# A change to a kernel

A Trainium2 kernel in raw Bass. Each change is traced through the code before it is run; then its result is given, and at the end why.

## The inputs

From the reference program:

~~~python
D_MODEL = 1024
BATCH = 1
SEQ = 512
DEPTH = 2
CHUNK = 64
LEFT_CHUNKS = 8
BAND = LEFT_CHUNKS + 1
N_HEADS = 16
HEAD_DIM = D_MODEL // N_HEADS
D_ATT = N_HEADS * HEAD_DIM
REL_CLIP = 128
N_REL = 2 * REL_CLIP + 1
D_RNN = ((4 * D_MODEL // 3 + 127) // 128) * 128
RNN_BLOCKS = 16
RNN_BLOCK_DIM = D_RNN // RNN_BLOCKS
CONV_WIDTH = 4
LRU_C = 8.0
D_FF = ((8 * D_MODEL // 3 + 127) // 128) * 128
EPS = 1e-6
IN_SPLITS = (D_RNN, 2 * D_RNN, 2 * D_RNN + D_ATT, 2 * D_RNN + 2 * D_ATT,
             2 * D_RNN + 3 * D_ATT, 2 * D_RNN + 3 * D_ATT + D_MODEL)
D_IN = 2 * D_RNN + 3 * D_ATT + 2 * D_MODEL
kernel_name = "hybrid_rglru_chunkattn_macaron"
_drawn_inputs = setup_inputs
def setup_inputs(seed: int = 0) -> dict:
    key = jax.random.key(seed)
    ks = jax.random.split(key, 32)
    nrm = lambda k, shape, scale: jax.random.normal(k, shape, jnp.float32) * scale
    gain = lambda k, shape: 1.0 + 0.02 * jax.random.normal(k, shape, jnp.float32)
    u = jax.random.uniform(ks[9], (DEPTH, D_RNN), jnp.float32, minval=0.9, maxval=0.999)
    a0 = u ** (1.0 / LRU_C)
    return {
        "x": nrm(ks[0], (BATCH, SEQ, D_MODEL), 1.0),
        "norm_ffn1": gain(ks[1], (DEPTH, D_MODEL)),
        "ffn1_w_gate": nrm(ks[2], (DEPTH, D_MODEL, D_FF), D_MODEL ** -0.5),
        "ffn1_w_up": nrm(ks[3], (DEPTH, D_MODEL, D_FF), D_MODEL ** -0.5),
        "ffn1_w_down": nrm(ks[4], (DEPTH, D_FF, D_MODEL), D_FF ** -0.5),
        "norm_mix": gain(ks[5], (DEPTH, D_MODEL)),
        "w_in": nrm(ks[6], (DEPTH, D_MODEL, D_IN), D_MODEL ** -0.5),
        "gate_bias": nrm(ks[7], (DEPTH, 2 * D_MODEL), 0.01),
        "conv_w": nrm(ks[8], (DEPTH, CONV_WIDTH, D_RNN), CONV_WIDTH ** -0.5),
        "conv_b": nrm(ks[10], (DEPTH, D_RNN), 0.01),
        "rg_w_a": nrm(ks[11], (DEPTH, RNN_BLOCKS, RNN_BLOCK_DIM, RNN_BLOCK_DIM), RNN_BLOCK_DIM ** -0.5),
        "rg_b_a": nrm(ks[12], (DEPTH, D_RNN), 0.01),
        "rg_w_x": nrm(ks[13], (DEPTH, RNN_BLOCKS, RNN_BLOCK_DIM, RNN_BLOCK_DIM), RNN_BLOCK_DIM ** -0.5),
        "rg_b_x": nrm(ks[14], (DEPTH, D_RNN), 0.01),
        "rg_lambda": jnp.log(a0) - jnp.log1p(-a0),
        "w_up_a": nrm(ks[15], (DEPTH, D_RNN, D_MODEL), D_RNN ** -0.5),
        "q_gain": gain(ks[16], (DEPTH, HEAD_DIM)),
        "k_gain": gain(ks[17], (DEPTH, HEAD_DIM)),
        "rel_table": nrm(ks[18], (DEPTH, N_HEADS, N_REL), 0.1),
        "w_up_b": nrm(ks[19], (DEPTH, D_ATT, D_MODEL), D_ATT ** -0.5),
        "w_out": nrm(ks[20], (DEPTH, D_MODEL, D_MODEL), D_MODEL ** -0.5),
        "norm_ffn2": gain(ks[21], (DEPTH, D_MODEL)),
        "ffn2_w_gate": nrm(ks[22], (DEPTH, D_MODEL, D_FF), D_MODEL ** -0.5),
        "ffn2_w_up": nrm(ks[23], (DEPTH, D_MODEL, D_FF), D_MODEL ** -0.5),
        "ffn2_w_down": nrm(ks[24], (DEPTH, D_FF, D_MODEL), D_FF ** -0.5),
    }
def setup_inputs(seed=0):
    import zlib
    import numpy as np
    out = dict(_drawn_inputs(seed))
    spreads = {}
    factors = {'norm_ffn1': 4.392,
     'norm_mix': 5.79,
     'gate_bias': 8.0,
     'rg_b_a': 23.293,
     'rg_b_x': 8.0,
     'q_gain': 8.0,
     'k_gain': 8.0,
     'rel_table': 7.362,
     'norm_ffn2': 4.984,
     'conv_b': 3.129}
    for name, (base, spread) in spreads.items():
        noise = np.random.default_rng([zlib.crc32(name.encode()), seed]).standard_normal(out[name].shape)
        drawn = base * np.exp(spread * noise) if base else spread * noise
        out[name] = __import__('jax').numpy.asarray(drawn.astype(out[name].dtype))
    for name, factor in factors.items():
        out[name] = (out[name] * factor).astype(out[name].dtype)
    return out
~~~

## The kernel

This version passes the check below. Parts that the changes do not touch are left out, as marked.

~~~python
from contextlib import ExitStack
import numpy as np
import concourse.bass as bass
from concourse import mybir
F32, F32R = mybir.dt.float32, mybir.dt.float32r
ACT, ALU = mybir.ActivationFunctionType, mybir.AluOpType
P = 128
D, S, DEPTH = 1024, 512, 2
HEADS, HD, CHUNK = 16, 64, 64
REL_CLIP, CONV, LRU_C, EPS = 128, 4, 8.0, 1e-6
RNN = ((4 * D // 3 + P - 1) // P) * P
RB = RNN // 16
FF = ((8 * D // 3 + P - 1) // P) * P
KD, KR, KF, KS = D // P, RNN // P, FF // P, S // P
PAIR = 2 * P
TURNS = FF // PAIR
SLOTS, AHEAD = 4, 3
CW = 4 * PAIR
XR0, YR0, Q0 = 0, RNN, 2 * RNN
K0, V0, G0 = Q0 + D, Q0 + 2 * D, Q0 + 3 * D
BANDS = [(m, g, k) for m in range(KR) for g in range(2) for k in (m - 1, m, m + 1) if 0 <= k < KR]
BPC = CW // P
RG_CHUNKS = -(-len(BANDS) // BPC)
G8 = [(0, 4), (4, 8)]
G22 = [(0, 4), (4, 8), (8, 12), (12, 16), (16, 20), (20, 22)]
G11A = [(0, 4), (4, 8), (8, 11)]
G11B = [(0, 3), (3, 6), (6, 9), (9, 11)]
UP_A = [G11A, G11A, G11B, G11B]
XR_CHUNKS = (KR // 2) * len(G8) + 1
FFN_CHUNKS = TURNS * 4 + (KD // 2) * len(G22)
MIX_CHUNKS = 2 * XR_CHUNKS + RG_CHUNKS + sum(map(len, UP_A)) + 2 * KD + 2 * KD + KD + KD + KD
CHUNKS = 2 * FFN_CHUNKS + MIX_CHUNKS
BEFORE_ATTENTION = FFN_CHUNKS + MIX_CHUNKS - 3 * KD
PAR, NPAR = {}, 0
# ... lines 35 to 38 left out
RELW = 2 * REL_CLIP + 1
RELPAD = 3 * P - 1
RELROW = 5 * P
LINE = 512
SMALL_END = 200
TURNED = [(0, KS * P, (0,)), (KS * P, KS * P, (1, 3)), (2 * KS * P, 2 * P, (2,))]
LATE, EARLY = (3, 2), (1, 0)
BANDS_HELD = 3
HALF_LN2 = 0.5 * float(np.log(2.0))
TINY = 1e-37
PER_TURN = {"hi_made": 4, "lo_made": 4, "chunk_begun": 4, "for_dve": 4, "silu_made": 2, "to_split": 2,
            "split_hi": 2, "split_lo": 2,
            **{f"bank_read{b}": 1 for b in range(4)}, **{f"raw_loaded{s}": 16 for s in range(SLOTS)}}
PER_LAYER = {
    "hi_made": CHUNKS, "lo_made": CHUNKS, "chunk_begun": CHUNKS, "for_act": 57, "for_dve": 147,
    "silu_made": 4 * TURNS,
    "square_made": 3 * KD + 2 * KD, "square_used": 3 * KD + 2 * KD, "rstd_made": 3,
    "to_split": 3 * KD + 4 * TURNS + KR + KD, "split_hi": 106, "split_lo": 98,
    "conv_begun": KR, "gated": KR, "tanh_made": KR, "logs_made": KR, "diff_made": KR, "drive_made": KR,
    "conv_step": 2 * KR, "scan_step": 2 * KR, "soft_step": 18, "lam_exp": 1, "decay_made": 1,
    "gelu_made": KR, "qk_made": 2 * KD, "qk_rstd": 2 * KD, "band_masked": 1,
    "scored": HEADS * KS, "exp_made": HEADS * KS, "inv_made": HEADS, "late_prob": HEADS * 2, "early_prob": HEADS * 2,
    "turned0": KD * 3, "turned1": KD * 3, "heads_out": KD, "gb_made": KD, "gb_act": KD,
    "bank_read0": 47, "bank_read1": 46, "bank_read2": 55, "bank_read3": 55,
    "bank_read4": 48, "bank_read5": 46, "bank_read6": 27, "bank_read7": 27,
    **{f"raw_loaded{s}": 16 * CHUNKS // SLOTS for s in range(SLOTS)},
    **{f"band_loaded{n}": 32 * len(range(n, HEADS, BANDS_HELD)) for n in range(BANDS_HELD)}, "par_loaded": 16}
class Count:
    def __init__(self, start):
        self.n, self.loops = start, {}
# ... lines 69 to 74 left out
    def __init__(self, sems, starts):
        self.names = {id(s): n for n, s in sems.items()}
        self.all = {n: Count(starts.get(n, 0)) for n in sems}
        self.open = {}
    def step(self, sem, by=1):
        self.all[self.names[id(sem)]].n += by
    def made(self, sem, by=1):
        self.step(sem, by)
        return by
    def now(self, sem, back=0):
        self.step(sem, -back)
        v = self.all[self.names[id(sem)]].value()
        self.step(sem, back)
        return v
    def next(self, sem, by=1):
        self.step(sem, by)
        return self.now(sem)
    def enter(self, kind, table, reg, first=0):
        self.open[kind] = (table, first, {n: c.n for n, c in self.all.items()})
        for n, c in self.all.items():
            c.loops[kind] = (reg, table.get(n, 0))
            c.n -= first * table.get(n, 0)
    def leave(self, kind, passes):
        table, first, before = self.open.pop(kind)
        for n, c in self.all.items():
            per = table.get(n, 0)
            made = c.n + first * per - before[n]
            assert made in (0, per), (kind, n, made, per)
            c.n = before[n] + made * (passes - first)
            del c.loops[kind]
def trunk(nc, x_in, w_gate1, w_up1, w_down1, w_in, rg_band, w_up_a, w_up_b, w_out, w_gate2, w_up2, w_down2,
          params, rel_rev, first_gain, out):
    rel_rows = nc.dram_tensor("rel_rows", (DEPTH * HEADS, RELROW), F32)
    rel_band = nc.dram_tensor("rel_band", (DEPTH * HEADS, P, S), F32)
    ctx = ExitStack()
    with ctx:
        def sb(name, shape, dt=F32):
            return ctx.enter_context(nc.sbuf_tensor(name, shape, dt))
        def sem(name):
            return ctx.enter_context(nc.semaphore(name))
        line_up = sb("line_up", [P, (LINE - (16384 + 4 * 32) % LINE) % LINE // 4])
        ident, ones, ones_head = sb("ident", [P, P]), sb("ones", [P, P]), sb("ones_head", [P, P])
# ... lines 117 to 122 left out
        next_gain = sb("next_gain", [P, KD])
        line_up_wide = sb("line_up_wide", [P, SMALL_END])
        x = sb("x", [P, KD, S])
        h_hi, h_lo = sb("h_hi", [P, KD, S], F32R), sb("h_lo", [P, KD, S], F32R)
        raw = sb("raw", [P, SLOTS, CW])
        whi, wlo = sb("whi", [P, SLOTS, CW], F32R), sb("wlo", [P, SLOTS, CW], F32R)
        tmp = sb("tmp", [P, 2, S])
        square = sb("square", [P, 2, S])
        rstd = square[:, 0, :]
        def views(*parts):
            made = []
            with ExitStack() as scope:
                for n, (name, shape, dt) in enumerate(parts):
                    made.append(scope.enter_context(nc.sbuf_tensor(name, shape, dt)))
            return made
        R = KR * S
        act_hi, act_lo, gate, _ = views(("act_hi", [P, KF, S], F32R), ("act_lo", [P, KF, S], F32R),
                                        ("gate", [P, 2, S], F32), ("pad_f", [P, 2048 - 8], F32))
        u, u_hi, u_lo, r = views(("u", [P, KR, S], F32), ("u_hi", [P, KR, S], F32R), ("u_lo", [P, KR, S], F32R),
                                 ("r", [P, KR, S], F32))
        _, scan, y = views(("pad_a", [P, R], F32), ("scan", [P, KR, S], F32), ("y", [P, KR, S], F32))
        ya_hi, _, ya_lo = views(("ya_hi", [P, KR, S], F32R), ("pad_b", [P, 2 * R], F32), ("ya_lo", [P, KR, S], F32R))
        TRI, N = P * (KS * (KS + 1) // 2), KD * S
# ... lines 146 to 149 left out
        o_hi, o_lo = views(("o_hi", [P, KD, S], F32R), ("o_lo", [P, KD, S], F32R))
        _, m_hi, m_lo = views(("pad_h", [P, 4 * N], F32), ("m_hi", [P, KD, S], F32R), ("m_lo", [P, KD, S], F32R))
        x_tok, rel_t = views(("x_tok", [P, KS, D], F32), ("rel_t", [DEPTH * HEADS, RELROW], F32))
        y_tok, = views(("y_tok", [P, KS, D], F32))
        prob = [p0, p1]
        qk = [q, k]
        pt = [[pt0[:, at:at + width] for at, width, _ in TURNED],
              [square[:, 0, :], square[:, 1, :], pt1_tail[:, :]]]
        bias_of = [tmp[:, 0, :], tmp[:, 1, :], band2[:, :]]
        ps = ctx.enter_context(nc.psum_tensor("ps", [P, 8, S], F32))
        hi_made, lo_made, chunk_begun = sem("hi_made"), sem("lo_made"), sem("chunk_begun")
        raw_loaded = [sem(f"raw_loaded{s}") for s in range(SLOTS)]
        for_act, for_dve = sem("for_act"), sem("for_dve")
        bank_read = [sem(f"bank_read{b}") for b in range(8)]
        silu_made = sem("silu_made")
        square_made, square_used, rstd_made = sem("square_made"), sem("square_used"), sem("rstd_made")
        to_split, split_hi, split_lo = sem("to_split"), sem("split_hi"), sem("split_lo")
        conv_begun, conv_step, gated, tanh_made = sem("conv_begun"), sem("conv_step"), sem("gated"), sem("tanh_made")
        logs_made, diff_made, drive_made = sem("logs_made"), sem("diff_made"), sem("drive_made")
        scan_step, soft_step = sem("scan_step"), sem("soft_step")
        lam_exp, decay_made = sem("lam_exp"), sem("decay_made")
        gelu_made, qk_made, qk_rstd = sem("gelu_made"), sem("qk_made"), sem("qk_rstd")
        scored, exp_made, inv_made = sem("scored"), sem("exp_made"), sem("inv_made")
        late_prob, early_prob = sem("late_prob"), sem("early_prob")
        turned, heads_out = [sem(f"turned{e}") for e in range(2)], sem("heads_out")
        gb_made, gb_act = sem("gb_made"), sem("gb_act")
        band_masked = sem("band_masked")
        band_loaded = [sem(f"band_loaded{n}") for n in range(BANDS_HELD)]
        par_loaded = sem("par_loaded")
# ... lines 179 to 196 left out
        rel_loaded, rel_padded, rel_stored, consts_made = (
            sem("rel_loaded"), sem("rel_padded"), sem("rel_stored"), sem("consts_made"))
        out_made, out_stored = [sem(f"out_made{h}") for h in range(2)], sem("out_stored")
        STARTS = {"lo_made": SLOTS}
        def counts(**starts):
            return Counts(counted, {**STARTS, **starts})
        def mix_bank(n):
            return 2 + n % 6
        XR_T, RG_T, YR_T, G_T, UA_T, QK_T = np.cumsum([0, KR, 2 * KR, KR, KD, KD]).tolist()
        V_BANKS = [2, 3, 4, 5, 6, 7, 4, 5]
        UB_T, OUT_T = 0, KD
        def score_bank(e, i):
            return 2 * e + i % 2
        TURN_BANK, OUT_BANK, GB_BANK = (4, 5), 6, 7
        block = ctx.enter_context(nc.Block())
        @block.sync
        def _(sp):
            C = counts(lo_made=0)
            place = [0]
            def load(src, shape):
                s = place[0] % SLOTS
                place[0] += 1
                sp.wait_ge(lo_made, C.next(lo_made))
                n = int(np.prod(shape))
                dst = raw[:, s, 0:n].rearrange("p (a b) -> p a b", a=shape[0]) if len(shape) == 2 else raw[:, s, 0:n]
                sp.dma_start(dst, src).then_inc(raw_loaded[s], 16)
            def rows(w, kt):
                return w.rearrange("l (k p) n -> p (l k) n", p=P)
            def pairs(w, kt, l, col, n_pairs, groups):
                v_ = rows(w, kt)
                for j in range(n_pairs):
                    for a, b in (groups[j] if isinstance(groups[0], list) else groups):
                        load(v_[:, bass.ds(l * kt + a, b - a), col + j * PAIR:col + (j + 1) * PAIR], (b - a, PAIR))
            def ffn(w_gate, w_up, w_down, l):
                g_, u_ = rows(w_gate, KD), rows(w_up, KD)
                with sp.Fori(0, TURNS) as i:
                    C.enter("turn", PER_TURN, i)
                    for w in (g_, u_):
                        for a, b in G8:
                            load(w[:, bass.ds(l * KD + a, 4), bass.ds(i * PAIR, PAIR)], (4, PAIR))
                    C.leave("turn", TURNS)
                pairs(w_down, KF, l, 0, KD // 2, G22)
            x_t = x_in.rearrange("b (t p) d -> p (b t) d", p=P)
            for n in range(KS):
                sp.dma_start(x_tok[:, n, :], x_t[:, n, :]).then_inc(x_loaded[n], 16)
            sp.dma_start(next_gain[:, :], first_gain).then_inc(gain_loaded, 16)
            sp.dma_start(rel_t[:, RELPAD:RELPAD + RELW], rel_rev).then_inc(rel_loaded, 16)
            with sp.Fori(0, DEPTH) as l:
                C.enter("layer", PER_LAYER, l)
                sp.wait_ge(par_free, l + 1)
                sp.dma_start(par[:, :].rearrange("p (a n) -> p a n", a=1),
                             params.rearrange("l p n -> p l n")[:, bass.ds(l, 1), :]).then_inc(par_loaded, 16)
                ffn(w_gate1, w_up1, w_down1, l)
                win = rows(w_in, KD)
# ... lines 251 to 289 left out
                        load(up_b[:, bass.ds(l * KD + a, b - a), j * PAIR:(j + 1) * PAIR], (b - a, PAIR))
                pairs(w_out, KD, l, 0, KD // 2, G8)
                ffn(w_gate2, w_up2, w_down2, l)
                C.leave("layer", DEPTH)
            for _ in range(AHEAD):
                load(rows(w_up_b, KD)[:, 0:4, 0:PAIR], (4, PAIR))
            out_t = out.rearrange("b (t p) d -> p (b t) d", p=P)
            for t in range(KS):
                for half in range(2):
                    sp.wait_ge(out_made[half], t + 1)
                    at = slice(half * S, (half + 1) * S)
                    sp.dma_start(out_t[:, t, at], y_tok[:, t, at]).then_inc(out_stored, 16)
            sp.wait_ge(out_stored, 2 * KS * 16)
        @block.gpsimd
        def _(pool):
            C = counts()
            nc.gpsimd.memset(soft[:, 0, :], 0.0).then_inc(chunk_begun, AHEAD)
            nc.gpsimd.memset(soft[:, 1, :], 0.0).then_inc(square_used, 2)
            nc.gpsimd.memset(soft[:, 2, :], 0.0).then_inc(par_free, 1)
            nc.gpsimd.memset(ident[:, :], 0.0).then_inc(consts_made, 1)
            nc.gpsimd.memset(ones[:, :], 1.0).then_inc(lo_made, SLOTS)
            nc.gpsimd.memset(ones_head[:, :], 0.0).then_inc(consts_made, 1)
            pool.wait_ge(consts_made, 2)
            nc.gpsimd.affine_select(out=ident[:, :], in_=ident[:, :], compare_op=ALU.not_equal, fill=1.0, base=0,
                                    pattern=[[-1, P]], channel_multiplier=1).then_inc(consts_made, 1)
            nc.gpsimd.memset(ones_head[0:HD, 0:HD], 1.0).then_inc(consts_made, 1)
            pool.wait_ge(consts_made, 4)
            nc.gpsimd.memset(ones_head[HD:P, HD:P], 1.0).then_inc(consts_made, 1)
            pool.wait_ge(consts_made, 5)
            def lo(c, s):
                pool.wait_ge(hi_made, c + 1)
                nc.gpsimd.tensor_tensor(wlo[:, s, :], raw[:, s, :], whi[:, s, :].bitcast(F32), ALU.subtract
                                        ).then_inc(lo_made, 1)
            for c in range(AHEAD):
                lo(c, c)
            with pool.Fori(0, DEPTH) as l:
                C.enter("layer", PER_LAYER, l)
                with pool.Fori(0, BEFORE_ATTENTION // SLOTS - 1) as n:
                    for s in range(SLOTS):
                        lo(l * CHUNKS + n * SLOTS + (AHEAD + s), (AHEAD + s) % SLOTS)
                def ring(c):
                    lo(l * CHUNKS + BEFORE_ATTENTION + c, (BEFORE_ATTENTION + c) % SLOTS)
                ring(-1)
                ring(0)
                ring(1)
                ring(2)
                for t in range(KD):
                    ring(AHEAD + t)
                with pool.Fori(0, (CHUNKS - BEFORE_ATTENTION - KD) // SLOTS) as n:
                    for s in range(SLOTS):
                        lo(l * CHUNKS + n * SLOTS + (BEFORE_ATTENTION + KD + AHEAD + s), (AHEAD + s) % SLOTS)
                C.leave("layer", DEPTH)
        @block.scalar
        def _(act):
            C = counts()
            place = [0]
            def ring(n=1):
                for _ in range(n):
                    s = place[0] % SLOTS
                    place[0] += 1
                    act.wait_ge(chunk_begun, C.next(chunk_begun))
                    act.wait_ge(raw_loaded[s], C.next(raw_loaded[s], 16))
                    nc.scalar.activation(whi[:, s, :], raw[:, s, :], ACT.Copy).then_inc(hi_made, C.made(hi_made))
            def col(name, j=0):
                return par[:, PAR[name] + j:PAR[name] + j + 1]
            def read(b, dst, func, **how):
                act.wait_ge(for_act, C.next(for_act))
                nc.scalar.activation(dst, ps[:, b, :], func, **how).then_inc(bank_read[b], C.made(bank_read[b]))
            def hi_of(dst, src):
                act.wait_ge(to_split, C.next(to_split))
                nc.scalar.activation(dst, src, ACT.Copy).then_inc(split_hi, C.made(split_hi))
            def squared(t, src):
                act.wait_ge(square_used, C.next(square_used))
                nc.scalar.activation(square[:, t % 2, :], src, ACT.Square).then_inc(square_made, C.made(square_made))
            def summed(ahead):
                C.step(square_used, ahead)
                act.wait_ge(square_used, C.now(square_used))
                C.step(square_used, -ahead)
            def rstd_from(b):
                act.preload_act_table_set("natural_log_exp_and_others")
                summed(2)
                nc.scalar.activation(rstd, ps[:, b, :], ACT.Ln, scale=1.0 / D, bias=EPS
                                     ).then_inc(bank_read[b], C.made(bank_read[b]))
                act.wait_ge(bank_read[b], C.now(bank_read[b]))
                nc.scalar.activation(rstd, rstd, ACT.Exp, scale=-0.5).then_inc(rstd_made, C.made(rstd_made))
            def renewed(t, b, to_ffn):
                C.step(bank_read[b])
                if to_ffn:
                    hi_of(h_hi[:, t, :], tmp[:, t % 2, :])
                else:
                    act.wait_ge(bank_read[b], C.now(bank_read[b]))
                if to_ffn or t < KD - 2:
                    squared(t, x[:, t, :])
                else:
                    C.step(square_used)
                    nc.scalar.activation(tmp[:, t % 2, :], x[:, t, :], ACT.Square
                                         ).then_inc(square_made, C.made(square_made))
            def ffn(to_ffn):
                with act.Fori(0, TURNS) as i:
                    C.enter("turn", PER_TURN, i)
                    ring(2)
                    for m in range(2):
                        C.step(bank_read[m])
                        act.wait_ge(bank_read[m], C.now(bank_read[m]))
                        nc.scalar.activation(gate[:, m, :], gate[:, m, :], ACT.Silu
                                             ).then_inc(silu_made, C.made(silu_made))
                    ring(2)
                    for m in range(2):
                        C.step(bank_read[2 + m])
                        hi_of(act_hi[:, :, :].rearrange("p k s -> p (k s)")[:, bass.ds((i * 2 + m) * S, S)],
                              tmp[:, m, :])
                    C.leave("turn", TURNS)
                for j in range(KD // 2):
                    ring(len(G22))
                    for t in (2 * j, 2 * j + 1):
                        renewed(t, 4 + t % 4, to_ffn)
            for t in range(KD + 1):
                if t < KD:
                    act.wait_ge(for_act, C.next(for_act))
                    nc.scalar.activation(x[:, t, :], ps[:, t, :], ACT.Copy
                                         ).then_inc(bank_read[t], C.made(bank_read[t]))
# ... lines 411 to 418 left out
            act.wait_ge(rel_stored, 16)
            act.dma_start(rel_band[:, :, :], bass.AP(rel_rows, P - 1, [[RELROW, DEPTH * HEADS], [-1, P], [1, S]])
                          ).then_inc(rel_stored, 16)
            with act.Fori(0, DEPTH) as l:
                C.enter("layer", PER_LAYER, l)
                C.step(par_loaded, 16)
                rstd_from(4)
                C.step(soft_step, 2)
                act.wait_ge(soft_step, C.now(soft_step))
                nc.scalar.activation(soft[:, 1, :], soft[:, 1, :], ACT.Exp, scale=-1.0
                                     ).then_inc(lam_exp, C.made(lam_exp))
                C.step(soft_step, 16)
                ffn(False)
# ... lines 432 to 440 left out
                def conv_hi(t):
                    act.wait_ge(bank_read[mix_bank(XR_T + t)], C.now(bank_read[mix_bank(XR_T + t)]))
                    nc.scalar.activation(u_hi[:, t, :], u[:, t, :], ACT.Copy).then_inc(split_hi, C.made(split_hi))
# ... lines 444 to 577 left out
                        ring(2)
                    renewed(t, mix_bank(OUT_T + t), True)
                rstd_from(4)
                ffn(True)
                C.leave("layer", DEPTH)
            for t in range(KS):
                act.wait_ge(for_act, C.next(for_act))
                nc.scalar.activation(y_tok[:, t, 0:S], ps[:, 2 * t, :], ACT.Copy).then_inc(out_made[0], 1)
        @block.vector
        def _(dve):
            C = counts(square_used=2)
            def col(name, j=0):
                return par[:, PAR[name] + j:PAR[name] + j + 1]
            def lo_of(dst, src, hi):
                dve.wait_ge(split_hi, C.next(split_hi))
                nc.vector.tensor_tensor(dst, src, hi.bitcast(F32), ALU.subtract).then_inc(split_lo, C.made(split_lo))
            def added(t):
                dve.wait_ge(square_made, C.next(square_made, 2 if t == 1 else 1))
# ... lines 596 to 605 left out
            def renewed(t, gain, first=False):
                if t >= 2 or not first:
                    dve.wait_ge(split_lo, C.now(split_lo))
                nc.vector.tensor_scalar(tmp[:, t % 2, :], x[:, t, :], gain, None, ALU.mult
                                        ).then_inc(to_split, C.made(to_split))
                if t >= 1:
                    lo_of(h_lo[:, t - 1, :], tmp[:, (t - 1) % 2, :], h_hi[:, t - 1, :])
                if t >= 2:
                    added(t - 1)
                if t == KD - 1:
                    lo_of(h_lo[:, t, :], tmp[:, t % 2, :], h_hi[:, t, :])
                    C.step(square_made)
                    C.step(square_used, 2)
            def norm(name):
                C.step(bank_read[0])
                dve.wait_ge(rstd_made, C.next(rstd_made))
                def scaled(t):
                    nc.vector.scalar_tensor_tensor(tmp[:, t % 2, :], x[:, t, :], col(name, t), rstd, ALU.mult,
                                                   ALU.mult).then_inc(to_split, C.made(to_split))
                scaled(0)
                scaled(1)
                for t in range(KD):
                    lo_of(h_lo[:, t, :], tmp[:, t % 2, :], h_hi[:, t, :])
                    if t + 2 < KD:
                        dve.wait_ge(split_lo, C.now(split_lo))
                        scaled(t + 2)
            def ffn(to_ffn):
                with dve.Fori(0, TURNS) as i:
                    C.enter("turn", PER_TURN, i)
                    for m in range(2):
                        dve.wait_ge(for_dve, C.next(for_dve))
                        nc.vector.tensor_tensor(gate[:, m, :], ps[:, m, :], rstd, ALU.mult
                                                ).then_inc(bank_read[m], C.made(bank_read[m]))
                    for m in range(2):
                        dve.wait_ge(split_lo, C.now(split_lo, 1 - m))
                        dve.wait_ge(for_dve, C.next(for_dve))
                        nc.vector.tensor_tensor(tmp[:, m, :], ps[:, 2 + m, :], rstd, ALU.mult
                                                ).then_inc(bank_read[2 + m], C.made(bank_read[2 + m]))
                    for m in range(2):
                        dve.wait_ge(silu_made, C.next(silu_made))
                        dve.wait_ge(bank_read[2 + m], C.now(bank_read[2 + m]))
                        nc.vector.tensor_tensor(tmp[:, m, :], tmp[:, m, :], gate[:, m, :], ALU.mult
                                                ).then_inc(to_split, C.made(to_split))
                    for m in range(2):
                        at = bass.ds((i * 2 + m) * S, S)
                        lo_of(act_lo[:, :, :].rearrange("p k s -> p (k s)")[:, at], tmp[:, m, :],
                              act_hi[:, :, :].rearrange("p k s -> p (k s)")[:, at])
                    C.leave("turn", TURNS)
                for t in range(KD):
                    dve.wait_ge(for_dve, C.next(for_dve))
                    nc.vector.scalar_tensor_tensor(x[:, t, :], ps[:, 4 + t % 4, :], 0.5, x[:, t, :], ALU.mult, ALU.add
                                                   ).then_inc(bank_read[4 + t % 4], C.made(bank_read[4 + t % 4]))
                    if to_ffn:
                        dve.wait_ge(bank_read[4 + t % 4], C.now(bank_read[4 + t % 4]))
                        renewed(t, next_gain[:, t:t + 1])
                    else:
                        squares_behind(t)
# ... lines 663 to 668 left out
                C.step(bank_read[t])
                dve.wait_ge(bank_read[t], C.now(bank_read[t]))
                renewed(t, next_gain[:, t:t + 1], True)
            with dve.Fori(0, DEPTH) as l:
                C.enter("layer", PER_LAYER, l)
                dve.wait_ge(par_loaded, C.next(par_loaded, 16))
                lam = par[:, PAR["lam"]:PAR["lam"] + KR]
                neg, z, c, e = (soft[:, n, :] for n in range(4))
                nc.vector.tensor_scalar(neg, lam, -1.0, None, ALU.mult).then_inc(soft_step, C.made(soft_step))
                dve.wait_ge(soft_step, C.now(soft_step))
                nc.vector.tensor_tensor(z, neg, lam, ALU.max).then_inc(soft_step, C.made(soft_step))
                C.step(bank_read[4])
                dve.wait_ge(rstd_made, C.next(rstd_made))
# ... lines 682 to 734 left out
                def yr_out(t):
                    dve.wait_ge(for_dve, C.next(for_dve))
                    nc.vector.tensor_copy(y[:, t, :], ps[:, mix_bank(YR_T + t), :]
                                      ).then_inc(bank_read[mix_bank(YR_T + t)], C.made(bank_read[mix_bank(YR_T + t)]))
# ... lines 739 to 882 left out
                C.step(bank_read[4])
                dve.wait_ge(rstd_made, C.next(rstd_made))
                nc.vector.tensor_copy(next_gain[:, :], par[:, PAR["ffn1_next"]:PAR["ffn1_next"] + KD]
                                      ).then_inc(par_free, 1)
                ffn(True)
                C.leave("layer", DEPTH)
            for t in range(KS):
                dve.wait_ge(for_dve, C.next(for_dve))
                nc.vector.tensor_copy(y_tok[:, t, S:D], ps[:, 2 * t + 1, :]).then_inc(out_made[1], 1)
        @block.tensor
        def _(pe):
            C = counts(square_used=2)
# ... lines 895 to 909 left out
            def columns(s, at, m):
                return whi[:, s, at + m * P:at + (m + 1) * P], wlo[:, s, at + m * P:at + (m + 1) * P]
            def pair(groups, kt, banks, hi, lo, ready, wait, behind=None):
                for g, (a, z) in enumerate(groups):
                    s = chunk()
                    for m, b in enumerate(banks):
                        if g == 0:
                            pe.wait_ge(bank_read[b], C.now(bank_read[b]))
                        for kk in range(a, z):
                            if wait and m == 0:
                                pe.wait_ge(split_lo, C.next(split_lo))
                            ins = product(b, *columns(s, (kk - a) * PAIR, m), hi[:, kk, :], lo[:, kk, :],
                                          kk == 0, kk == kt - 1)
                        if g == len(groups) - 1:
                            ins.then_inc(ready, C.made(ready))
                            C.step(bank_read[b])
                    if behind:
                        behind(g)
# ... lines 928 to 934 left out
            def summed(b, parts):
                last = len(parts) - 1
                C.step(square_made, KD - last)
                pe.wait_ge(square_used, C.next(square_used, KD - last - 1))
                pe.wait_ge(bank_read[b], C.now(bank_read[b]))
                for n, part in enumerate(parts):
                    if n:
                        pe.wait_ge(square_made, C.next(square_made))
                    pe.matmul(ps[:, b, :], ones[:, :], part, start=n == 0, stop=n == last
                              ).then_inc(square_used, C.made(square_used))
                C.step(bank_read[b])
            def ffn():
                pair(G8, KD, (0, 1), h_hi, h_lo, for_dve, True,
                     lambda g: g == 0 and summed(4, [square[:, 0, :], square[:, 1, :]]))
                pair(G8, KD, (2, 3), h_hi, h_lo, for_dve, False)
                with pe.Fori(1, TURNS) as i:
                    C.enter("turn", PER_TURN, i, 1)
                    pair(G8, KD, (0, 1), h_hi, h_lo, for_dve, False)
                    pair(G8, KD, (2, 3), h_hi, h_lo, for_dve, False)
                    C.leave("turn", TURNS)
                for j in range(KD // 2):
                    pair(G22, KF, (4 + 2 * (j % 2), 5 + 2 * (j % 2)), act_hi, act_lo, for_dve, j == 0)
            pe.wait_ge(consts_made, 5)
            for n in range(KS):
                pe.wait_ge(x_loaded[n], 16)
                for t in range(KD):
                    ins = pe.transpose(ps[:, t, n * P:(n + 1) * P], x_tok[:, n, t * P:(t + 1) * P], ident[:, :])
                    if n == KS - 1:
                        ins.then_inc(for_act, C.made(for_act))
                        C.step(bank_read[t])
            with pe.Fori(0, DEPTH) as l:
                C.enter("layer", PER_LAYER, l)
                ffn()
                summed(0, [square[:, 1, :], tmp[:, 0, :], tmp[:, 1, :]])
                for t in range(0, KR - 1, 2):
# ... lines 970 to 1106 left out
                for m in range(2):
                    b = mix_bank(UB_T + m)
                    for kk in range(*G8[1]):
                        ins = product(b, *columns(s, (kk - G8[1][0]) * PAIR, m), o_hi[:, kk, :], o_lo[:, kk, :],
                                      False, kk == KD - 1)
                    ins.then_inc(for_dve, C.made(for_dve))
                    C.step(bank_read[b])
                for t in range(2, KD, 2):
                    pair(G8, KD, (mix_bank(UB_T + t), mix_bank(UB_T + t + 1)), o_hi, o_lo, for_dve, False)
                for t in range(0, KD, 2):
                    pair(G8, KD, (mix_bank(OUT_T + t), mix_bank(OUT_T + t + 1)), m_hi, m_lo, for_dve, t == 0)
                ffn()
                C.leave("layer", DEPTH)
            for b in range(1, 8):
                pe.wait_ge(bank_read[b], C.now(bank_read[b]))
            for t in range(KS):
                for half in range(2):
                    for n in range(KD // 2):
                        ins = pe.transpose(ps[:, 2 * t + half, n * P:(n + 1) * P],
                                           x[:, half * (KD // 2) + n, t * P:(t + 1) * P], ident[:, :])
                    ins.then_inc(for_dve if half else for_act, C.made(for_dve if half else for_act))
def tri(i):
    return P * (i * (i + 1) // 2)
def kernel(**inputs):
    import concourse.bacc as bacc
    from concourse.bass_utils import run_bass_kernel_spmd as run
    a = {n: np.ascontiguousarray(v) for n, v in inputs.items()}
    def tiles(v):
        return v.reshape(DEPTH, -1, P).transpose(0, 2, 1)
    conv = a["conv_w"].reshape(DEPTH, CONV * RNN)
    params = np.concatenate(
        [tiles(v) for v in (np.roll(a["norm_ffn1"], -1, axis=0), a["norm_mix"], a["norm_ffn2"], a["gate_bias"])]
        + [tiles(conv)]
        + [tiles(a[n]) for n in ("conv_b", "rg_b_a", "rg_b_x", "rg_lambda")]
        + [np.concatenate([a[n], a[n]], axis=1)[:, :, None] for n in ("q_gain", "k_gain")], axis=2)
    band = np.zeros((DEPTH, P, len(BANDS) * P), np.float32)
    for n, (m, g, kk) in enumerate(BANDS):
        for blk in range(RNN // RB):
            r0, r1 = max(blk * RB, kk * P), min((blk + 1) * RB, (kk + 1) * P)
            c0, c1 = max(blk * RB, m * P), min((blk + 1) * RB, (m + 1) * P)
            if r0 < r1 and c0 < c1:
                w = a["rg_w_x" if g else "rg_w_a"]
                band[:, r0 - kk * P:r1 - kk * P, n * P + c0 - m * P:n * P + c1 - m * P] = \
                    w[:, blk, r0 - blk * RB:r1 - blk * RB, c0 - blk * RB:c1 - blk * RB]
    rel = a["rel_table"][:, :, ::-1].reshape(DEPTH * HEADS, RELW)
    arrays = {
        "x": a["x"], "w_gate1": a["ffn1_w_gate"], "w_up1": a["ffn1_w_up"], "w_down1": a["ffn1_w_down"],
        "w_in": a["w_in"], "rg_band": band, "w_up_a": a["w_up_a"], "w_up_b": a["w_up_b"], "w_out": a["w_out"],
        "w_gate2": a["ffn2_w_gate"], "w_up2": a["ffn2_w_up"], "w_down2": a["ffn2_w_down"], "params": params,
        "rel_rev": rel, "first_gain": tiles(a["norm_ffn1"])[0],
    }
    arrays = {f"in_{n}": np.ascontiguousarray(v) for n, v in arrays.items()}
    nc = bacc.Bacc("TRN2", target_bir_lowering=False, num_devices=1)
    args = [nc.dram_tensor(n, v.shape, mybir.dt.from_np(v.dtype), kind="ExternalInput").ap()
            for n, v in arrays.items()]
    args.append(nc.dram_tensor("out", (1, S, D), F32, kind="ExternalOutput").ap())
    trunk(nc, *args)
    return run(nc, [arrays], core_ids=[0]).results[0]["out"]
~~~

## The check

Each version is built for the chip and then run in the instruction-level simulator with its race detector on. The run must end, and the outputs must be finite and agree with the reference within bounds. A version can fail by a data race, a semaphore race, a deadlock, NaN or inf, wrong values, a read of memory that it has not written, or a refusal by the build. The simulator fills memory that was never written with NaN and refuses most reads of bytes that still belong to an earlier tile. The race detector takes semaphore waits and drains, with what follows from them, as order. Queue order serves between TensorE's matmuls and transposes, except in the row-tile case below; on another engine it does not order a compute instruction's write after an earlier compute instruction's read, whatever the distance. It also counts as data races, when nothing orders them, two engines on one PSUM bank and 32-partition quadrant, reads included; two matmuls from different row tiles of one tiling mode into one bank and quadrant; and two Pool instructions in which different Q7 cores both read or both write the same 16 partitions, the cores being counted from each operand's start partition. A wait on an engine's compute instruction covers its earlier compute instructions. Most reads of SBUF or PSUM bytes last written under another tensor's name are refused, padding included.

## Change 1, to the kernel above

~~~diff
--- before.py
+++ after.py
@@ -43,26 +43,13 @@
 SMALL_END = 200
 TURNED = [(0, KS * P, (0,)), (KS * P, KS * P, (1, 3)), (2 * KS * P, 2 * P, (2,))]
 LATE, EARLY = (3, 2), (1, 0)
+ENDS = [(0, KD // 2), (KD // 2, KD - 2), (KD - 2, KD - 1), (KD - 1, KD)]
 BANDS_HELD = 3
 HALF_LN2 = 0.5 * float(np.log(2.0))
 TINY = 1e-37
 PER_TURN = {"hi_made": 4, "lo_made": 4, "chunk_begun": 4, "for_dve": 4, "silu_made": 2, "to_split": 2,
             "split_hi": 2, "split_lo": 2,
             **{f"bank_read{b}": 1 for b in range(4)}, **{f"raw_loaded{s}": 16 for s in range(SLOTS)}}
-PER_LAYER = {
-    "hi_made": CHUNKS, "lo_made": CHUNKS, "chunk_begun": CHUNKS, "for_act": 57, "for_dve": 147,
-    "silu_made": 4 * TURNS,
-    "square_made": 3 * KD + 2 * KD, "square_used": 3 * KD + 2 * KD, "rstd_made": 3,
-    "to_split": 3 * KD + 4 * TURNS + KR + KD, "split_hi": 106, "split_lo": 98,
-    "conv_begun": KR, "gated": KR, "tanh_made": KR, "logs_made": KR, "diff_made": KR, "drive_made": KR,
-    "conv_step": 2 * KR, "scan_step": 2 * KR, "soft_step": 18, "lam_exp": 1, "decay_made": 1,
-    "gelu_made": KR, "qk_made": 2 * KD, "qk_rstd": 2 * KD, "band_masked": 1,
-    "scored": HEADS * KS, "exp_made": HEADS * KS, "inv_made": HEADS, "late_prob": HEADS * 2, "early_prob": HEADS * 2,
-    "turned0": KD * 3, "turned1": KD * 3, "heads_out": KD, "gb_made": KD, "gb_act": KD,
-    "bank_read0": 47, "bank_read1": 46, "bank_read2": 55, "bank_read3": 55,
-    "bank_read4": 48, "bank_read5": 46, "bank_read6": 27, "bank_read7": 27,
-    **{f"raw_loaded{s}": 16 * CHUNKS // SLOTS for s in range(SLOTS)},
-    **{f"band_loaded{n}": 32 * len(range(n, HEADS, BANDS_HELD)) for n in range(BANDS_HELD)}, "par_loaded": 16}
 class Count:
     def __init__(self, start):
         self.n, self.loops = start, {}
@@ -110,6 +97,12 @@
     with ctx:
         def sb(name, shape, dt=F32):
             return ctx.enter_context(nc.sbuf_tensor(name, shape, dt))
+        def views(*parts):
+            made = []
+            with ExitStack() as scope:
+                for n, (name, shape, dt) in enumerate(parts):
+                    made.append(scope.enter_context(nc.sbuf_tensor(name, shape, dt)))
+            return made
         def sem(name):
             return ctx.enter_context(nc.semaphore(name))
         line_up = sb("line_up", [P, (LINE - (16384 + 4 * 32) % LINE) % LINE // 4])
@@ -123,18 +116,14 @@
         next_gain = sb("next_gain", [P, KD])
         line_up_wide = sb("line_up_wide", [P, SMALL_END])
         x = sb("x", [P, KD, S])
-        h_hi, h_lo = sb("h_hi", [P, KD, S], F32R), sb("h_lo", [P, KD, S], F32R)
+        h_hi, h_lo = views(("h_hi", [P, KD, S], F32R), ("h_lo", [P, KD, S], F32R))
+        y_tok, = views(("y_tok", [P, KS, D], F32))
+        sb("h_and_y_tok", [P, 2, KD, S])
         raw = sb("raw", [P, SLOTS, CW])
         whi, wlo = sb("whi", [P, SLOTS, CW], F32R), sb("wlo", [P, SLOTS, CW], F32R)
         tmp = sb("tmp", [P, 2, S])
         square = sb("square", [P, 2, S])
         rstd = square[:, 0, :]
-        def views(*parts):
-            made = []
-            with ExitStack() as scope:
-                for n, (name, shape, dt) in enumerate(parts):
-                    made.append(scope.enter_context(nc.sbuf_tensor(name, shape, dt)))
-            return made
         R = KR * S
         act_hi, act_lo, gate, _ = views(("act_hi", [P, KF, S], F32R), ("act_lo", [P, KF, S], F32R),
                                         ("gate", [P, 2, S], F32), ("pad_f", [P, 2048 - 8], F32))
@@ -150,7 +139,6 @@
         o_hi, o_lo = views(("o_hi", [P, KD, S], F32R), ("o_lo", [P, KD, S], F32R))
         _, m_hi, m_lo = views(("pad_h", [P, 4 * N], F32), ("m_hi", [P, KD, S], F32R), ("m_lo", [P, KD, S], F32R))
         x_tok, rel_t = views(("x_tok", [P, KS, D], F32), ("rel_t", [DEPTH * HEADS, RELROW], F32))
-        y_tok, = views(("y_tok", [P, KS, D], F32))
         prob = [p0, p1]
         qk = [q, k]
         pt = [[pt0[:, at:at + width] for at, width, _ in TURNED],
@@ -197,6 +185,12 @@
         rel_loaded, rel_padded, rel_stored, consts_made = (
             sem("rel_loaded"), sem("rel_padded"), sem("rel_stored"), sem("consts_made"))
         out_made, out_stored = [sem(f"out_made{h}") for h in range(2)], sem("out_stored")
+        end_turned = [sem(f"end_turned{h}") for h in range(2)]
+        def end_block(n, c):
+            if c == 0:
+                return ps[:, n * KS // 2:(n + 1) * KS // 2, :]
+            a, b = ENDS[c]
+            return ps[:, 2 * (c - 1) + n, 0:KS // 2 * (b - a) * P].rearrange("p (t w) -> p t w", t=KS // 2)
         STARTS = {"lo_made": SLOTS}
         def counts(**starts):
             return Counts(counted, {**STARTS, **starts})
@@ -241,8 +235,8 @@
                 sp.dma_start(x_tok[:, n, :], x_t[:, n, :]).then_inc(x_loaded[n], 16)
             sp.dma_start(next_gain[:, :], first_gain).then_inc(gain_loaded, 16)
             sp.dma_start(rel_t[:, RELPAD:RELPAD + RELW], rel_rev).then_inc(rel_loaded, 16)
-            with sp.Fori(0, DEPTH) as l:
-                C.enter("layer", PER_LAYER, l)
+            for l in range(DEPTH):
+                final = l == DEPTH - 1
                 sp.wait_ge(par_free, l + 1)
                 sp.dma_start(par[:, :].rearrange("p (a n) -> p a n", a=1),
                              params.rearrange("l p n -> p l n")[:, bass.ds(l, 1), :]).then_inc(par_loaded, 16)
@@ -290,16 +284,14 @@
                         load(up_b[:, bass.ds(l * KD + a, b - a), j * PAIR:(j + 1) * PAIR], (b - a, PAIR))
                 pairs(w_out, KD, l, 0, KD // 2, G8)
                 ffn(w_gate2, w_up2, w_down2, l)
-                C.leave("layer", DEPTH)
-            for _ in range(AHEAD):
-                load(rows(w_up_b, KD)[:, 0:4, 0:PAIR], (4, PAIR))
             out_t = out.rearrange("b (t p) d -> p (b t) d", p=P)
-            for t in range(KS):
-                for half in range(2):
-                    sp.wait_ge(out_made[half], t + 1)
-                    at = slice(half * S, (half + 1) * S)
-                    sp.dma_start(out_t[:, t, at], y_tok[:, t, at]).then_inc(out_stored, 16)
-            sp.wait_ge(out_stored, 2 * KS * 16)
+            half = KS // 2
+            for c, (a, b) in enumerate(ENDS):
+                for n in range(2):
+                    sp.wait_ge(out_made[n], c + 1)
+                    sp.dma_start(out_t[:, n * half:(n + 1) * half, a * P:b * P],
+                                 y_tok[:, n * half:(n + 1) * half, a * P:b * P]).then_inc(out_stored, 16)
+            sp.wait_ge(out_stored, 2 * len(ENDS) * 16)
         @block.gpsimd
         def _(pool):
             C = counts()
@@ -322,11 +314,11 @@
                                         ).then_inc(lo_made, 1)
             for c in range(AHEAD):
                 lo(c, c)
-            with pool.Fori(0, DEPTH) as l:
-                C.enter("layer", PER_LAYER, l)
+            for l in range(DEPTH):
+                final = l == DEPTH - 1
                 with pool.Fori(0, BEFORE_ATTENTION // SLOTS - 1) as n:
                     for s in range(SLOTS):
-                        lo(l * CHUNKS + n * SLOTS + (AHEAD + s), (AHEAD + s) % SLOTS)
+                        lo(n * SLOTS + (l * CHUNKS + AHEAD + s), (AHEAD + s) % SLOTS)
                 def ring(c):
                     lo(l * CHUNKS + BEFORE_ATTENTION + c, (BEFORE_ATTENTION + c) % SLOTS)
                 ring(-1)
@@ -335,10 +327,11 @@
                 ring(2)
                 for t in range(KD):
                     ring(AHEAD + t)
-                with pool.Fori(0, (CHUNKS - BEFORE_ATTENTION - KD) // SLOTS) as n:
+                with pool.Fori(0, (CHUNKS - BEFORE_ATTENTION - KD) // SLOTS - final) as n:
                     for s in range(SLOTS):
-                        lo(l * CHUNKS + n * SLOTS + (BEFORE_ATTENTION + KD + AHEAD + s), (AHEAD + s) % SLOTS)
-                C.leave("layer", DEPTH)
+                        lo(n * SLOTS + (l * CHUNKS + BEFORE_ATTENTION + KD + AHEAD + s), (AHEAD + s) % SLOTS)
+                if final:
+                    lo(DEPTH * CHUNKS - 1, SLOTS - 1)
         @block.scalar
         def _(act):
             C = counts()
@@ -384,7 +377,7 @@
                     C.step(square_used)
                     nc.scalar.activation(tmp[:, t % 2, :], x[:, t, :], ACT.Square
                                          ).then_inc(square_made, C.made(square_made))
-            def ffn(to_ffn):
+            def ffn(to_ffn, ends=False):
                 with act.Fori(0, TURNS) as i:
                     C.enter("turn", PER_TURN, i)
                     ring(2)
@@ -400,9 +393,12 @@
                               tmp[:, m, :])
                     C.leave("turn", TURNS)
                 for j in range(KD // 2):
-                    ring(len(G22))
+                    ring(len(G22) - (AHEAD if ends and j == KD // 2 - 1 else 0))
                     for t in (2 * j, 2 * j + 1):
-                        renewed(t, 4 + t % 4, to_ffn)
+                        if ends:
+                            C.step(bank_read[4 + t % 4])
+                        else:
+                            renewed(t, 4 + t % 4, to_ffn)
             for t in range(KD + 1):
                 if t < KD:
                     act.wait_ge(for_act, C.next(for_act))
@@ -419,8 +415,8 @@
             act.wait_ge(rel_stored, 16)
             act.dma_start(rel_band[:, :, :], bass.AP(rel_rows, P - 1, [[RELROW, DEPTH * HEADS], [-1, P], [1, S]])
                           ).then_inc(rel_stored, 16)
-            with act.Fori(0, DEPTH) as l:
-                C.enter("layer", PER_LAYER, l)
+            for l in range(DEPTH):
+                final = l == DEPTH - 1
                 C.step(par_loaded, 16)
                 rstd_from(4)
                 C.step(soft_step, 2)
@@ -578,11 +574,11 @@
                         ring(2)
                     renewed(t, mix_bank(OUT_T + t), True)
                 rstd_from(4)
-                ffn(True)
-                C.leave("layer", DEPTH)
-            for t in range(KS):
-                act.wait_ge(for_act, C.next(for_act))
-                nc.scalar.activation(y_tok[:, t, 0:S], ps[:, 2 * t, :], ACT.Copy).then_inc(out_made[0], 1)
+                ffn(True, final)
+            for c, (a, b) in enumerate(ENDS):
+                act.wait_ge(end_turned[0], c + 1)
+                nc.scalar.activation(y_tok[:, 0:KS // 2, a * P:b * P], end_block(0, c), ACT.Copy
+                                     ).then_inc(out_made[0], 1)
         @block.vector
         def _(dve):
             C = counts(square_used=2)
@@ -629,7 +625,7 @@
                     if t + 2 < KD:
                         dve.wait_ge(split_lo, C.now(split_lo))
                         scaled(t + 2)
-            def ffn(to_ffn):
+            def ffn(to_ffn, ends=False):
                 with dve.Fori(0, TURNS) as i:
                     C.enter("turn", PER_TURN, i)
                     for m in range(2):
@@ -655,7 +651,13 @@
                     dve.wait_ge(for_dve, C.next(for_dve))
                     nc.vector.scalar_tensor_tensor(x[:, t, :], ps[:, 4 + t % 4, :], 0.5, x[:, t, :], ALU.mult, ALU.add
                                                    ).then_inc(bank_read[4 + t % 4], C.made(bank_read[4 + t % 4]))
-                    if to_ffn:
+                    if ends:
+                        for c in {KD - 3: (0, 1), KD - 1: (2, 3)}.get(t, ()):
+                            a, b = ENDS[c]
+                            dve.wait_ge(end_turned[1], c + 1)
+                            nc.vector.tensor_copy(y_tok[:, KS // 2:KS, a * P:b * P], end_block(1, c)
+                                                  ).then_inc(out_made[1], 1)
+                    elif to_ffn:
                         dve.wait_ge(bank_read[4 + t % 4], C.now(bank_read[4 + t % 4]))
                         renewed(t, next_gain[:, t:t + 1])
                     else:
@@ -669,8 +671,8 @@
                 C.step(bank_read[t])
                 dve.wait_ge(bank_read[t], C.now(bank_read[t]))
                 renewed(t, next_gain[:, t:t + 1], True)
-            with dve.Fori(0, DEPTH) as l:
-                C.enter("layer", PER_LAYER, l)
+            for l in range(DEPTH):
+                final = l == DEPTH - 1
                 dve.wait_ge(par_loaded, C.next(par_loaded, 16))
                 lam = par[:, PAR["lam"]:PAR["lam"] + KR]
                 neg, z, c, e = (soft[:, n, :] for n in range(4))
@@ -884,11 +886,7 @@
                 dve.wait_ge(rstd_made, C.next(rstd_made))
                 nc.vector.tensor_copy(next_gain[:, :], par[:, PAR["ffn1_next"]:PAR["ffn1_next"] + KD]
                                       ).then_inc(par_free, 1)
-                ffn(True)
-                C.leave("layer", DEPTH)
-            for t in range(KS):
-                dve.wait_ge(for_dve, C.next(for_dve))
-                nc.vector.tensor_copy(y_tok[:, t, S:D], ps[:, 2 * t + 1, :]).then_inc(out_made[1], 1)
+                ffn(True, final)
         @block.tensor
         def _(pe):
             C = counts(square_used=2)
@@ -943,7 +941,27 @@
                     pe.matmul(ps[:, b, :], ones[:, :], part, start=n == 0, stop=n == last
                               ).then_inc(square_used, C.made(square_used))
                 C.step(bank_read[b])
-            def ffn():
+            def end_turn(c):
+                a, b = ENDS[c]
+                for n in range(2):
+                    block_ = end_block(n, c)
+                    for t in range(KS // 2):
+                        for f in range(a, b):
+                            at = (n * KS // 2 + t) * P
+                            ins = pe.transpose(block_[:, t, (f - a) * P:(f - a + 1) * P], x[:, f, at:at + P], ident[:, :])
+                    ins.then_inc(end_turned[n], 1)
+            def ending(g):
+                if g == 0:
+                    for b in range(KS):
+                        pe.wait_ge(bank_read[b], C.now(bank_read[b]))
+                    end_turn(0)
+                if g == 2:
+                    for b in (4, 5):
+                        pe.wait_ge(bank_read[b], C.now(bank_read[b]))
+                    for n in range(2):
+                        pe.wait_ge(out_made[n], 1)
+                    end_turn(1)
+            def ffn(ends=False):
                 pair(G8, KD, (0, 1), h_hi, h_lo, for_dve, True,
                      lambda g: g == 0 and summed(4, [square[:, 0, :], square[:, 1, :]]))
                 pair(G8, KD, (2, 3), h_hi, h_lo, for_dve, False)
@@ -953,7 +971,8 @@
                     pair(G8, KD, (2, 3), h_hi, h_lo, for_dve, False)
                     C.leave("turn", TURNS)
                 for j in range(KD // 2):
-                    pair(G22, KF, (4 + 2 * (j % 2), 5 + 2 * (j % 2)), act_hi, act_lo, for_dve, j == 0)
+                    pair(G22, KF, (4 + 2 * (j % 2), 5 + 2 * (j % 2)), act_hi, act_lo, for_dve, j == 0,
+                         ending if ends and j == KD // 2 - 1 else None)
             pe.wait_ge(consts_made, 5)
             for n in range(KS):
                 pe.wait_ge(x_loaded[n], 16)
@@ -962,8 +981,8 @@
                     if n == KS - 1:
                         ins.then_inc(for_act, C.made(for_act))
                         C.step(bank_read[t])
-            with pe.Fori(0, DEPTH) as l:
-                C.enter("layer", PER_LAYER, l)
+            for l in range(DEPTH):
+                final = l == DEPTH - 1
                 ffn()
                 summed(0, [square[:, 1, :], tmp[:, 0, :], tmp[:, 1, :]])
                 for t in range(0, KR - 1, 2):
@@ -1115,16 +1134,10 @@
                     pair(G8, KD, (mix_bank(UB_T + t), mix_bank(UB_T + t + 1)), o_hi, o_lo, for_dve, False)
                 for t in range(0, KD, 2):
                     pair(G8, KD, (mix_bank(OUT_T + t), mix_bank(OUT_T + t + 1)), m_hi, m_lo, for_dve, t == 0)
-                ffn()
-                C.leave("layer", DEPTH)
-            for b in range(1, 8):
+                ffn(final)
+            for c, b in ((2, 6), (3, 7)):
                 pe.wait_ge(bank_read[b], C.now(bank_read[b]))
-            for t in range(KS):
-                for half in range(2):
-                    for n in range(KD // 2):
-                        ins = pe.transpose(ps[:, 2 * t + half, n * P:(n + 1) * P],
-                                           x[:, half * (KD // 2) + n, t * P:(t + 1) * P], ident[:, :])
-                    ins.then_inc(for_dve if half else for_act, C.made(for_dve if half else for_act))
+                end_turn(c)
 def tri(i):
     return P * (i * (i + 1) // 2)
 def kernel(**inputs):
~~~

### Trace

1. The hunks, in order.
 - `ENDS` is added and `PER_LAYER` is removed.
 - `views` moves up. `h_hi`, `h_lo` and `y_tok` become views over one place, held by `sb("h_and_y_tok", [P, 2, KD, S])`. The old `y_tok` view is removed.
 - `end_turned[0..1]` and `end_block` are new.
 - SP: the layer loop becomes a Python loop, the three trailing loads go, and the stores follow `ENDS`.
 - Pool: the loop is unrolled, the last layer's tail loop is one trip shorter, and one `lo` is added.
 - ACT: `ffn(to_ffn, ends)` drops three ring steps and all `renewed` calls at the end, and four copies into `y_tok` follow.
 - DVE: `ends` puts four copies inside the down loop in place of `renewed`.
 - PE: `end_turn` and `ending` transpose x into banks 0 to 5; the old trailing transposes go.

2. Constants: KD=8, KS=4, KR=11, KF=22, TURNS=11. `ENDS` = (0,4), (4,6), (6,7), (7,8). FFN_CHUNKS = 44+24 = 68. XR_CHUNKS = 11, there are 62 bands so RG_CHUNKS = 8, and UP_A gives 14. MIX_CHUNKS = 22+8+14+16+16+8+8+8 = 100. CHUNKS = 236 and BEFORE_ATTENTION = 144.

3. Do semaphore values change when the layer loop is unrolled? The old `leave` asserted `made in (0, per)` and carried per-layer totals forward, so a linear count in layer 1 equals the former start + total. The "turn" loops keep `enter` and `leave`, which adds all 11 passes. `place[0]` skips 40 per FFN on SP and ACT and 36 on PE, both a multiple of 4, and 236 is a multiple of 4, so slots match. `bass.ds(l * KD + a, 4)` takes a Python integer. The left-out part of the body (lines 251 to 289, 444 to 577 and others) cannot be traced here.

4. Does the Pool stream reach exactly 472 chunks? First 0..2. Layer 0: 35 trips of 4 give 3..142, `ring(-1..2)` gives 143..146, eight more give 147..154, and 21 trips give 155..238. Layer 1 starts at 239: 239..378, 379..382, 383..390, then 20 trips from 391 give 391..470, and `lo(DEPTH * CHUNKS - 1, SLOTS - 1)` is 471 in slot 3. 471 % 4 = 3. No gap and no repeat.

5. ACT must make the same 472. Ring steps run three ahead of PE. In the last FFN's j=3, PE uses 466..471, and ACT formerly made 469..474; `ring(6 - 3)` makes 469..471. SP loads 2*236 = 472 chunks without the dropped three. Load k waits `lo_made` >= k+1, with 4 initial, so it needs chunk k-4 split. The three streams agree.

6. Can this tail deadlock? `chunk` is left out, but `chunk_begun` starts at 3, and ACT's ring for 471 asks for 472, which is the begin of PE chunk 468, g=2 of j=3. `ending(2)` comes after the products of g=2, then waits `out_made[0]` >= 1. ACT supplies that after its ring and `end_turned[0]` >= 1, set after g=0. DVE at t=5 waits `end_turned[1]` >= 1, also set after g=0, copies, then waits for 2. PE's `end_turn(1)` needs `bank_read` of banks 4 and 5 for t=4 and 5, already issued by DVE, and both `out_made` >= 1, already issued too. DVE then takes t=6 and 7, whose `for_dve` comes at g=5. PE next waits bank_read[6] and [7], and DVE reaches copies 2 and 3. Each wait has an earlier supplier.

7. Are the x blocks finished when transposed? `end_turn(0)` reads f 0..3. The j=2 pair waited on banks 4 and 5 (t=0, 1) and j=3 on banks 6 and 7 (t=2, 3). The DVE instruction that increments `bank_read` is itself the one writing `x[:, t, :]`. `end_turn(1)` reads f 4 and 5: j=2 has stepped banks 4 and 5, so `C.now` asks for t=4 and 5. After `ffn`, bank 6 covers f=6 and bank 7 covers f=7.

8. Bank by bank. c=0 puts n=0 in banks 0, 1 (`n * KS // 2` = 0) and n=1 in banks 2, 3; the waits on bank_read[0..3] cover the last turn's DVE reads. c=1 uses bank 0 for ACT and bank 1 for DVE, 2*2*128 = 512 columns each; both `out_made` >= 1 free banks 0..3. c=2 uses banks 2 and 3, 256 columns, last read by DVE in c=0 and covered by the same wait. c=3 uses banks 4 and 5, read last at t=4, 5, waited for in `ending(2)`. ACT may read bank 0 while PE writes bank 1, which are different banks. The j=3 accumulation stays in banks 6 and 7, so a transpose's clearing of bits cannot touch it: the Trainium skill's PSUM page limits the zero region to the output's own bank.

9. Indexing: `at = (n * KS // 2 + t) * P` gives tokens 0, 128 for n=0 and 256, 384 for n=1. For c=1 the output is `block_[:, t, (f - 4) * P...]` with t step 256 columns. The copy writes `y_tok[:, 2n + t, f * P...]`. Token t*128+p and feature f*128+column agree with `out_t`. Shapes match: [128, 2, 512], [128, 2, 256], [128, 2, 128] twice.

10. Operand legality: the c=0 copies read two banks in one instruction, 1024 fp32 elements. The Trainium skill's advanced-details page says trn2 allows reading several PSUM banks in one instruction, and 1024 is under ScalarE's PSUM limit of 4K. Each transpose writes 128 columns inside one bank, fp32 in and out.

11. Memory: `h_hi` and `h_lo` took 32 KiB contiguous, and the holder [P, 2, 8, 512] takes the same, so `raw` and all later tensors keep their addresses. `y_tok`, 4*1024*4 = 16 KiB, lies exactly over `h_hi`. Would a copy overwrite `h_hi` in use? PE's last reads are the gate and up products, before the down pairs on the in-order PE, and `end_turned` covers them. DVE's reads of `h_hi` in `lo_of` precede `split_lo`, which PE's first pair waited on for all eight blocks, with ACT's writes behind `split_hi`. So both ACT's and DVE's writes into `y_tok` are ordered after every access. Using the old place would have met `act_hi`, still read in j=3; the move avoids that.

12. Names: SP reads `y_tok` only in blocks whose `out_made[n]` >= c+1 has been met, written under that name. The ACT and DVE parts are t 0..1 and t 2..3, disjoint. Nothing writes or reads `h_and_y_tok`. Final wait: 2*4*16 = 128, eight stores of 16, a full total.

13. Removed `renewed` calls: in the last layer its products (`h_hi`, `h_lo`, squares) fed only a following FFN, and no further `summed(4)` runs. ACT, DVE and PE all omit their share, so no wait on `split_hi`, `square_made` or `to_split` remains without its increment. In layer 0 `ends` is False and the path is unchanged. `c` in the DVE `ffn` is local and does not disturb `neg, z, c, e`.

14. Weighing: no fault was found in the printed lines. The riskiest new access is the write of `y_tok` over `h_hi` while the down product still runs; `act.wait_ge(end_turned[0], c + 1)` and its DVE counterpart close it, with PE's `split_lo` waits behind them. Residual doubt lies in left-out lines that might depend on the layer loop. The forecast is that it passes.

Verdict before the run: it passes the check (chance of passing: 87 in 100).

### Result

The version passed the check. It also gave the right result on a Trainium2 chip.

## Why change 1 passed

A near version failed with a data race:

~~~text
PsumBankConflict: PSUM bank conflict (core 0): PE WRITE(ps) and the earlier Activation READ(ps) both use PSUM bank 0, partitions 0-31, and nothing orders them: the earlier instruction is Activation instruction #1428 and engine PE is only synchronized with Activation instructions through #1427.
Prior Instruction I-3750 : ACT Activation wait:S[end_turned0]>=2 out=[dt.float32@y_tok_set+512:[[4096, 128], [1024, 2], [1, 256]]] in=[dt.float32@ps_set:[[4096, 128], [512, 2], [1, 256]], 0, 1, 0] func=ActivationFunctionType.Copy  update:S[out_made0]++1
[cut]
~~~

From that version to this one:

~~~diff
--- before.py
+++ after.py
@@ -187,4 +187,9 @@
         out_made, out_stored = [sem(f"out_made{h}") for h in range(2)], sem("out_stored")
         end_turned = [sem(f"end_turned{h}") for h in range(2)]
+        def end_block(n, c):
+            if c == 0:
+                return ps[:, n * KS // 2:(n + 1) * KS // 2, :]
+            a, b = ENDS[c]
+            return ps[:, 2 * (c - 1) + n, 0:KS // 2 * (b - a) * P].rearrange("p (t w) -> p t w", t=KS // 2)
         STARTS = {"lo_made": SLOTS}
         def counts(**starts):
@@ -573,5 +578,5 @@
             for c, (a, b) in enumerate(ENDS):
                 act.wait_ge(end_turned[0], c + 1)
-                nc.scalar.activation(y_tok[:, 0:KS // 2, a * P:b * P], ps[:, 0:KS // 2, end_columns(a, b)], ACT.Copy
+                nc.scalar.activation(y_tok[:, 0:KS // 2, a * P:b * P], end_block(0, c), ACT.Copy
                                      ).then_inc(out_made[0], 1)
         @block.vector
@@ -651,6 +656,6 @@
                             a, b = ENDS[c]
                             dve.wait_ge(end_turned[1], c + 1)
-                            nc.vector.tensor_copy(y_tok[:, KS // 2:KS, a * P:b * P],
-                                                  ps[:, KS // 2:KS, end_columns(a, b)]).then_inc(out_made[1], 1)
+                            nc.vector.tensor_copy(y_tok[:, KS // 2:KS, a * P:b * P], end_block(1, c)
+                                                  ).then_inc(out_made[1], 1)
                     elif to_ffn:
                         dve.wait_ge(bank_read[4 + t % 4], C.now(bank_read[4 + t % 4]))
@@ -940,8 +945,9 @@
                 a, b = ENDS[c]
                 for n in range(2):
-                    for t in range(n * KS // 2, (n + 1) * KS // 2):
+                    block_ = end_block(n, c)
+                    for t in range(KS // 2):
                         for f in range(a, b):
-                            at = f % (KD // 2) * P
-                            ins = pe.transpose(ps[:, t, at:at + P], x[:, f, t * P:(t + 1) * P], ident[:, :])
+                            at = (n * KS // 2 + t) * P
+                            ins = pe.transpose(block_[:, t, (f - a) * P:(f - a + 1) * P], x[:, f, at:at + P], ident[:, :])
                     ins.then_inc(end_turned[n], 1)
             def ending(g):
@@ -1133,6 +1139,4 @@
                 pe.wait_ge(bank_read[b], C.now(bank_read[b]))
                 end_turn(c)
-def end_columns(a, b):
-    return slice(a % (KD // 2) * P, (a % (KD // 2) + b - a) * P)
 def tri(i):
     return P * (i * (i + 1) // 2)
~~~

The weak place is the transposes after `ffn(final)`: `end_turn(2)` and `end_turn(3)` wait only on `bank_read[6]` and `bank_read[7]`, not on a later `out_made`. What keeps them right is `ps[:, 2 * (c - 1) + n, ...]`: c=1 takes banks 0 and 1, c=2 banks 2 and 3, c=3 banks 4 and 5. PE therefore never writes a bank whose c=1 or c=2 copy may still be running. Reuse is covered too: banks 0 to 3 by `pe.wait_ge(out_made[n], 1)`, banks 4 and 5 by their `bank_read` waits in `ending(2)`.

The near version put every block of token tile t in bank t, at columns from `end_columns`. Its message names the ACT copy waiting `S[end_turned0]>=2`, at `y_tok_set+512` (feature block 4, so c=1), reading 256 columns in each of banks 0 and 1. PE then wrote bank 0, synchronized only through #1427, likely the c=0 copy. The PE instruction is not printed; it is likely c=2's first transpose, in columns 256 to 383. Disjoint columns do not help: the check and the PSUM page of the Trainium skill both count a conflict per bank and 32-partition quadrant.

The trace in hindsight. The forecast was right. Step 8 decided it: it gave the banks of each block and the wait that frees them. It left unsaid that c=2 and c=3 must avoid the banks of the copy just before, though its bank numbers show it.

Step 3 is false where "turn" `leave` "adds all 11 passes": PE enters with first = 1, so `passes - first` adds 10, the first turn being written out.

Step 6 leaned on the unprinted `chunk`; steps 3 and 14 left the unprinted layer body open. The simulator pass settles those doubts for the check, and the right result on the chip stands beside it.

To carry over. When PSUM evacuation is split into blocks that overlap further TensorE writes, check for each block that its banks differ from those of any copy not yet waited for; disjoint columns of one bank are not enough.
